# A change to a kernel

A Trainium2 kernel in Tile. Each change is traced through the code before it is run; then its result is given, and at the end why.

## The inputs

From the reference program:

~~~python
D_MODEL = 1024
BATCH = 1
SEQ = 1024
DEPTH = 2
DEC_BATCH = 1
DEC_SEQ = 32
PAST_LEN = 512
CHUNK = 64
N_EVEN = (DEPTH + 1) // 2
N_ODD = DEPTH // 2
PLE_DIM = 256
D_FF = -(-8 * D_MODEL // (3 * 256)) * 256
DEEPNORM_ALPHA = (2 * DEPTH) ** 0.25
DEEPNORM_BETA = (8 * DEPTH) ** -0.25
POOL_WIDTH = D_MODEL // 2
POOL_WINDOWS = (2, 4, 8, 16)
POOL_GROUP = POOL_WIDTH // len(POOL_WINDOWS)
POOL_HIST = max(POOL_WINDOWS) - 1
CONV_WIDTH = D_MODEL // 2
CONV_K = 3
EVEN_PROJ = POOL_WIDTH + 3 * CONV_WIDTH
SGU_WIDTH = D_MODEL // 2
SGU_BLOCK = 128
SGU_GROUPS = 4
SGU_GDIM = SGU_WIDTH // SGU_GROUPS
SSM_INNER = D_MODEL // 2
SSM_HEADDIM = 64
SSM_HEADS = SSM_INNER // SSM_HEADDIM
SSM_GROUPS = 2
SSM_STATE = 128
SSM_CONV_K = 4
SSM_XBC = SSM_INNER + 2 * SSM_GROUPS * SSM_STATE
ODD_PROJ = 2 * SGU_WIDTH + SSM_INNER + SSM_XBC + SSM_HEADS
MIX_WIDTH = D_MODEL
kernel_name = 'hybrid_pool_conv_sgu_ssd_stream_step'
_first_inputs = setup_inputs
~~~

The reference program's inputs, by name, type and shape:

~~~text
x_prompt: float32 [1, 1024, 1024]
x_sample: float32 [1, 32, 1024]
p_prompt: float32 [2, 1, 1024, 256]
p_sample: float32 [2, 1, 32, 256]
state_pool: float32 [1, 1, 15, 512]
state_conv: float32 [1, 1, 2, 512]
state_ssm_conv: float32 [1, 1, 3, 1024]
state_ssm: float32 [1, 1, 8, 64, 128]
w_in_even: float32 [1, 1024, 2048]
pool_mix_w: float32 [1, 4, 128, 128]
pool_scale: float32 [1, 512]
conv_w: float32 [1, 3, 512]
w_out_even: float32 [1, 1024, 1024]
w_in_odd: float32 [1, 1024, 2568]
sgu_w: float32 [1, 4, 128, 128]
sgu_b: float32 [1, 4, 128]
sgu_ln_g: float32 [1, 512]
sgu_ln_b: float32 [1, 512]
ssm_conv_w: float32 [1, 4, 1024]
ssm_conv_b: float32 [1, 1024]
ssm_dt_bias: float32 [1, 8]
ssm_a_log: float32 [1, 8]
ssm_d: float32 [1, 8]
ssm_norm_w: float32 [1, 512]
w_out_odd: float32 [1, 1024, 1024]
ln1_g: float32 [2, 1024]
ln1_b: float32 [2, 1024]
ln2_g: float32 [2, 1024]
ln2_b: float32 [2, 1024]
w_ff1: float32 [2, 1024, 2816]
w_ff3: float32 [2, 1024, 2816]
w_ff2: float32 [2, 2816, 1024]
w_ple: float32 [2, 256, 1024]
w_ple_gate: float32 [2, 1024, 1024]
~~~

## The kernel

This version passes the check below. Parts that the changes do not touch are left out, as marked.

~~~python
from contextlib import ExitStack
import numpy as np
import concourse.bass as bass
from concourse import mybir
F32 = mybir.dt.float32
F32R = mybir.dt.float32r
AF = mybir.ActivationFunctionType
ALU = mybir.AluOpType
PSUM = bass.MemoryType.PSUM
DRAM = bass.MemoryType.DRAM
P = 128
SEQ, DEC = 1024, 32
T = SEQ + DEC
D = 1024
KD = D // P
DFF = 2816
NF = DFF // P
NG = NF // 2
ALPHA = 4.0**0.25
EPS = 1e-5
CH = [(0, 384), (384, 384), (768, 288)]
TH = T // 2
WINDOWS = (2, 4, 8, 16)
DV = 520
UNIT = 2 * DV
LN_A, LN_B, LN_C, LN_D, LN_S = 4.0, 5.0, 2.0, 4.0, 1.0
SSD_US, SGU_US = 6.0, 6.0
WARM = 4
def tok_loc(tt):
    if tt < 6:
        return tt // 3, (tt % 3) * P, P
    if tt < 8:
        return 2, (tt - 6) * P, P
    return 2, 256, DEC
def col(ap, n):
    return ap.unsqueeze(2).to_broadcast([ap.shape[0], ap.shape[1], n])
class Weights:
    AHEAD = 4
    def __init__(self, nc, pool, order):
        self.nc, self.pool, self.count, self.rest = nc, pool, 0, None
        self.made, self.items, self.temps = [], self._make(order), None
    def place(self):
        self.count += 1
        self.rest = None
        return self.pool.tile([P, 2, T], F32R, tag="w", name=f"w{self.count}", bufs=4)
    def half(self):
        if self.rest is None:
            t = self.place()
            self.rest = t[:, :, TH:TH + 512]
            return t[:, :, 0:512]
        t, self.rest = self.rest, None
        return t
    def raw(self, src):
        self.count += 1
        raw = self.pool.tile([P, T], F32, tag="raw", name=f"raw{self.count}", bufs=2)[:, :src.shape[1]]
        self.nc.sync.dma_start(out=raw, in_=src)
        return raw
    def temp(self, n):
        self.count += 1
        return self.temps.tile([P, TH], F32, tag="bf", name=f"bf{self.count}", bufs=5)[:, :n]
    def split(self, t, x):
        hi, lo = t[:, 0, :], t[:, 1, :]
        self.nc.scalar.activation(hi, x, AF.Copy)
        self.nc.vector.tensor_tensor(lo, x, hi.bitcast(F32), op=ALU.subtract)
        return hi, lo
    def sub(self, a, b, op=ALU.subtract):
        t = self.temp(a.shape[1])
        self.nc.vector.tensor_tensor(t, a, b, op=op)
        return t
    def _make(self, order):
        for kind, key, src in order:
            if kind == "steps":
                yield from src()
            elif kind == "unit":
                raw = self.raw(src)
                yield key, 2, self.split(self.place()[:, :, :src.shape[1]], raw)
            elif kind == "22":
                yield key, 1, self.split(self.half(), self.raw(src[1][:, 512:1024]))
            else:
                r0, r1 = (self.raw(v) for v in src)
                a11, a12, a21, a22 = (r[:, h * 512:(h + 1) * 512] for r in (r0, r1) for h in range(2))
                own = lambda x: (key, 1, self.split(self.half(), x))
                if kind != "sums":
                    yield own(a11)
                if kind == "own":
                    yield own(a12)
                s1 = self.sub(a21, a22, ALU.add)
                s2 = self.sub(s1, a11)
                if kind != "own":
                    yield own(s2)
                    yield own(self.sub(a11, a21))
                    yield own(s1)
                if kind == "all":
                    yield own(a12)
                if kind != "sums":
                    yield own(self.sub(a12, s2))
                if kind == "all":
                    yield own(a22)
    def prefetch(self, n=AHEAD):
        while sum(m[1] for m in self.made) < n:
            item = next(self.items, None)
            if item is None:
                return
            self.made.append(item)
    def get(self, *keys):
        while len(self.made) < len(keys):
            self.made.append(next(self.items))
        out = []
        for key in keys:
            k, _, value = self.made.pop(0)
            assert k == key, (k, key)
            out.append(value)
        self.prefetch()
        return out
def plan(a, steps, ple):
    order = []
    def add(name, *ids):
        for i in ids:
            order.append(("unit", (name, i), a[name][i]))
    for layer in range(2):
        if layer == 0:
            add("w_in0", *range(16))
        else:
            for name, n in (("w_xbc", 8), ("w_dv", 4), ("w_u", 4), ("w_z", 4)):
                add(name, *range(n))
        add(f"w_out{layer}", *range(8))
        for f in range(2):
            add(f"w1_{layer}", f)
            add(f"w3_{layer}", f)
        def blocks(kind, g):
            for w in (1, 3):
                order.append((kind, (layer, w, g), [a[f"w{w}_{layer}"][2 * g + i] for i in range(2)]))
        for kind in ("own", "sums", "22"):
            blocks(kind, 1)
        for g in range(2, NG):
            blocks("all", g)
        order.append(("steps", None, lambda layer=layer: steps(layer)))
        order.append(("steps", None, lambda layer=layer: ple(layer)))
# ... lines 139 to 143 left out
    def __init__(self, kernel):
        super().__init__([None] * len(CH))
        self.kernel, self.pieces = kernel, [0] * len(CH)
    def __getitem__(self, c):
        while self.pieces[c] < KD // 2:
            self.kernel.step()
        return super().__getitem__(c)
class Kernel:
    def __init__(self, nc, tc, a):
        self.nc, self.tc, self.a = nc, tc, a
        self.pe_us, self.deferred = 0.0, []
    def defer(self, us, fn):
        self.deferred.append((self.pe_us + us, fn))
    def step(self):
        self.deferred.sort(key=lambda d: d[0])
        self.deferred.pop(0)[1]()
    def flush(self):
        while self.deferred:
            self.step()
    def passed(self, columns):
        self.pe_us += columns / 2400
        while self.deferred and min(d[0] for d in self.deferred) <= self.pe_us:
            self.step()
    def mm3(self, ps, w, sel, x, k, lo, n, first, last):
        nc = self.nc
        wh, wl = w[0][sel], w[1][sel]
        xh, xl = x[0][:, k, lo:lo + n], x[1][:, k, lo:lo + n]
        nc.tensor.matmul(ps, wh, xh, start=first, stop=False)
        nc.tensor.matmul(ps, wl, xh, start=False, stop=False)
        nc.tensor.matmul(ps, wh, xl, start=False, stop=last)
    def bank(self, tag="mm"):
        self.nbank = getattr(self, "nbank", 0) + 1
        return self.psum.tile([P, 512], F32, tag=tag, name=f"{tag}{self.nbank}", bufs=self.psum_bufs[tag])
    def feature_mm(self, w, x, c, kk=KD, sel=None, k0=0):
        n = CH[c][1]
        ps = self.bank()
        for k in range(kk):
            self.mm3(ps[:, :n], w, sel(k), x[c], k0 + k, 0, n, k == 0, k == kk - 1)
        self.passed(3 * kk * n)
        return ps
    @staticmethod
    def in_sel(k):
        return (slice(None), slice(k * P, (k + 1) * P))
    def build(self):
        nc, tc, a = self.nc, self.tc, self.a
        with ExitStack() as ctx:
            const = ctx.enter_context(tc.tile_pool(name="const", bufs=1))
            dram = ctx.enter_context(tc.tile_pool(name="dram", bufs=1, space=DRAM))
            ring = ctx.enter_context(tc.tile_pool(name="ring", bufs=1, side="right"))
# ... lines 193 to 195 left out
            self.stream = const.tile([P, KD, T], F32, name="stream")
# ... lines 197 to 204 left out
            cst = const.tile([P, 3 * P + 64], F32, name="cst")
# ... lines 206 to 208 left out
            prm = const.tile([P, 124], F32, name="prm")
# ... lines 210 to 216 left out
            self.mhalf = const.tile([P, 8], F32, name="mhalf")
            nc.vector.memset(self.mhalf, -0.5)
            self.rD = const.tile([P, 1], F32, name="rD")
# ... lines 220 to 223 left out
            self.spill = dram.tile([P, KD, T], F32, name="spill")
            self.acd = dram.tile([72, P], F32, name="acd")
            self.hidden = [dram.tile([P, 2, 2, NG, TH], F32, name=f"hidden{i}") for i in range(2)]
            for layer in range(2):
                (self.layer1_mixer if layer else self.layer0_mixer)(self.x)
                with ExitStack() as stack:
                    self.hp = stack.enter_context(tc.tile_pool(name=f"h{layer}", bufs=1, reuse_waits="tile"))
                    self.w.temps = self.hp
                    self.tail(layer)
                    self.tp = stack.enter_context(tc.tile_pool(name=f"t{layer}", bufs=1, reuse_waits="tile"))
                    self.psum = stack.enter_context(
                        tc.tile_pool(name=f"psb{layer}", bufs=1, space=PSUM, reuse_waits="tile")
# ... lines 236 to 240 left out
    def operand(self, name, dtype=F32R):
        self.xh, self.xl = (self.const.tile([P, KD, T], dtype, tag=f"x{q}", name=f"x{q}{name}", bufs=1) for q in "hl")
        self.x = [[x[:, :, t0:t0 + n] for x in (self.xh, self.xl)] for t0, n in CH]
    def split(self, x, ks, src):
        nc = self.nc
        nc.scalar.activation(x[0][:, ks, :], src, AF.Copy)
        nc.vector.tensor_tensor(x[1][:, ks, :], src, x[0][:, ks, :].bitcast(F32), op=ALU.subtract)
    def layer0_mixer(self, x):
        nc, tc, a = self.nc, self.tc, self.a
        W = 15 + SEQ + 15 + DEC
        with ExitStack() as ctx:
            mp = ctx.enter_context(tc.tile_pool(name="mix0", bufs=1, reuse_waits="tile"))
            self.psum = ctx.enter_context(
                tc.tile_pool(name="ps0", bufs=1, space=PSUM, reuse_waits="tile")
            )
            self.psum_bufs = {"mm": 6, "ms": 2}
            wg = mp.tile([P, 4, P], F32, name="wg")
            nc.sync.dma_start(out=wg, in_=a["pmix"])
            pool_out = mp.tile([P, 4, 30], F32, name="pool_out")
            conv_out = mp.tile([P, 4, 4], F32, name="conv_out")
            yf = [mp.tile([P, KD, CH[c][1]], F32, tag=f"yf{c}", name=f"yf{c}") for c in range(3)]
# ... lines 262 to 267 left out
            for g0 in (0, 2):
                units = self.w.get(("w_in0", g0), ("w_in0", g0 + 1))
                us = []
                for i in range(2):
                    u = mp.tile([P, W], F32, tag="u", name=f"u{g0 + i}", bufs=2)
# ... lines 273 to 275 left out
                for c, (t0, n) in enumerate(CH):
                    for w, u in zip(units, us):
                        ps = self.feature_mm(w, x, c, sel=self.in_sel)
                        if c < 2:
                            nc.scalar.activation(u[:, 15 + t0:15 + t0 + n], ps[:, :n], AF.Copy)
                        else:
                            nc.scalar.activation(u[:, 15 + t0:15 + SEQ], ps[:, :SEQ - t0], AF.Copy)
                            nc.scalar.activation(u[:, 30 + SEQ:W], ps[:, SEQ - t0:n], AF.Copy)
                for i, u in enumerate(us):
                    g = g0 + i
                    s, step = u, 1
                    while step < WINDOWS[g]:
                        s2 = mp.tile([P, W], F32, tag="s", name=f"s{g}_{step}", bufs=2)
                        nc.vector.tensor_tensor(
                            s2[:, 2 * step - 1:W], s[:, 2 * step - 1:W], s[:, step - 1:W - step], op=ALU.add
                        )
                        s, step = s2, 2 * step
                    d = mp.tile([P, T], F32, tag="d", name=f"d{g}", bufs=2)
                    r = 1.0 / WINDOWS[g]
# ... lines 295 to 300 left out
                    nc.vector.tensor_tensor(d[:, 0:16], d[:, 0:16], u[:, 15:31], op=ALU.subtract)
                    nc.scalar.activation(pool_out[:, g, 0:15], u[:, SEQ:SEQ + 15], AF.Copy)
                    nc.scalar.activation(pool_out[:, g, 15:30], u[:, W - 15:W], AF.Copy)
                    ds.append(d)
                    for c, (t0, n) in enumerate(CH):
                        ps = self.bank("ms")
                        nc.tensor.matmul(ps[:, :n], wg[:, g, :], d[:, t0:t0 + n], start=True, stop=True)
                        nc.scalar.activation(yf[c][:, g, :], ps[:, :n], AF.Copy, scale=self.pscale[:, g:g + 1])
            nc.scalar.dma_start(out=a["o_pool"], in_=pool_out)
            for i in range(4):
                units = self.w.get(*[("w_in0", 4 + 3 * i + j) for j in range(3)])
                chp = mp.tile([P, 4 + T], F32, tag="chp", name=f"chp{i}", bufs=2)
                nc.vector.memset(chp[:, 0:2], 0.0)
                nc.sync.dma_start(out=chp[:, 2 + SEQ:4 + SEQ], in_=a["hconv"][:, i, :])
                for c, (t0, n) in enumerate(CH):
                    pc, ph, pb = (self.feature_mm(w, x, c, sel=self.in_sel) for w in units)
                    cs = mp.tile([P, 384], F32, tag="cs", name=f"cs{i}_{c}", bufs=2)
                    nc.scalar.activation(cs[:, :n], pc[:, :n], AF.Copy)
                    parts = [(0, n, 2 + t0)] if c < 2 else [(0, SEQ - t0, 2 + t0), (SEQ - t0, n, 4 + SEQ)]
                    for s, e, o in parts:
                        nc.vector.tensor_tensor(chp[:, o:o + e - s], ph[:, s:e], cs[:, s:e], op=ALU.mult)
                    m = n if c < 2 else n + 2
                    cv = mp.tile([P, 384], F32, tag="cv", name=f"cv{i}_{c}", bufs=2)
                    nc.scalar.activation(cv[:, :m], chp[:, t0:t0 + m], AF.Copy, scale=self.cw[:, 0, i:i + 1])
                    for k in (1, 2):
                        nc.vector.scalar_tensor_tensor(
# ... lines 327 to 329 left out
                    for s, e, o in parts:
                        v = s if s == 0 else s + 2
                        nc.vector.tensor_tensor(yf[c][:, 4 + i, s:e], pb[:, s:e], cv[:, v:v + e - s], op=ALU.mult)
                nc.scalar.activation(conv_out[:, i, 0:2], chp[:, SEQ:SEQ + 2], AF.Copy)
                nc.scalar.activation(conv_out[:, i, 2:4], chp[:, 2 + T:4 + T], AF.Copy)
            nc.scalar.dma_start(out=a["o_conv"], in_=conv_out)
            for c in range(3):
                for k in range(0, KD, 2):
                    self.split(self.x[c], slice(k, k + 2), yf[c][:, k:k + 2, :])
    def layer1_mixer(self, x):
        nc, tc, a = self.nc, self.tc, self.a
        W = 3 + SEQ + 3 + DEC
        with ExitStack() as ctx:
            mp = ctx.enter_context(tc.tile_pool(name="mix1", bufs=1, reuse_waits="tile"))
            self.psum = ctx.enter_context(
                tc.tile_pool(name="ps1", bufs=1, space=PSUM, reuse_waits="tile")
# ... lines 346 to 348 left out
            row = mp.tile([P, 1560], F32, name="row")
# ... lines 350 to 353 left out
            self.ws = mp.tile([P, 4, P], F32, name="ws")
# ... lines 355 to 359 left out
            cout = mp.tile([P, KD, 6], F32, name="cout")
            self.eal = mp.tile([P, 8], F32, name="eal")
            nc.scalar.activation(self.eal, alog, AF.Exp)
            post = self.acc
            cp = tc.tile_pool(name="conv1", bufs=1, reuse_waits="tile")
            cpool = cp.__enter__()
            ws, pres = {}, {}
            for m, c in [(0, 0), (1, 0), (0, 1), (0, 2), (1, 1), (1, 2)] + [(m, c) for m in range(2, 8) for c in range(3)]:
                if c == 0:
                    (ws[m],) = self.w.get(("w_xbc", m))
                    pres[m] = cpool.tile([P, W], F32, tag="pre", name=f"pre{m}", bufs=2)
# ... lines 371 to 382 left out
                cv = cpool.tile([P, 384], F32, tag="scv", name=f"scv{m}_{c}", bufs=2)
# ... lines 384 to 402 left out
            self.sp = ctx.enter_context(tc.tile_pool(name="scan1", bufs=1, reuse_waits="tile"))
            self.u = [mp.tile([P, 4, CH[c][1]], F32, tag=f"u1{c}", name=f"u1{c}") for c in range(3)]
            self.ys = [mp.tile([P, 512], F32, tag=f"ys{tt}", name=f"ys{tt}") for tt in range(9)]
            self.xb = mp.tile([P, 72], F32, name="xb")
            nc.vector.memset(self.xb, 0.0)
            for (tt, c0), ps in self.token_mm("w_dv", x, DV, [(0, 264), (264, 256)]):
                _, _, L = tok_loc(tt)
                if c0 == 0:
                    v = self.sp.tile([P, 512], F32, tag="tmp", name=f"v{tt}", bufs=3)
# ... lines 412 to 420 left out
            for m in range(4):
                (w,) = self.w.get(("w_u", m))
                for c, (t0, n) in enumerate(CH):
                    ps = self.feature_mm(w, x, c, sel=self.in_sel)
                    g = self.sp.tile([P, 512], F32, tag="tmp", name=f"gu{m}_{c}", bufs=3)
# ... lines 426 to 430 left out
            for (tt, _), ps in self.token_mm("w_z", x, 512, [(0, 512)]):
                c, off, L = tok_loc(tt)
                z = self.sp.tile([P, 512], F32, tag="tmp", name=f"z{tt}", bufs=3)
# ... lines 434 to 445 left out
    def transposed(self, c):
        nc, y = self.nc, self.x[c]
        n = CH[c][1]
        for j in range(4):
            ps = self.bank("ms")
            for tt in range(9):
                cc, off, L = tok_loc(tt)
                if cc == c:
                    nc.tensor.transpose(
                        ps[:, off:off + L], self.ys[tt][:L, j * P:(j + 1) * P], self.ident[:L, :L]
                    )
            nc.scalar.activation(y[0][:, 4 + j, :], ps[:, :n], AF.Copy, scale=self.nw[:, j:j + 1])
            nc.vector.scalar_tensor_tensor(
                out=y[1][:, 4 + j, :], in0=ps[:, :n], scalar=self.nw[:, j:j + 1],
                in1=y[0][:, 4 + j, :].bitcast(F32), op0=ALU.mult, op1=ALU.subtract,
            )
    def token_mm(self, name, x, width, parts):
        nc = self.nc
        jobs = [(tt, c0, cols) for tt in range(9) for c0, cols in parts]
        units = self.w.get(*[(name, i) for i in range(3)])
        def some(job, ps, ks):
            tt, c0, cols = job
            c, off, L = tok_loc(tt)
            for k in ks:
                hi, lo = units[k // 2]
                s = slice((k % 2) * width + c0, (k % 2) * width + c0 + cols)
                xh, xl = x[c][0][:, k, off:off + L], x[c][1][:, k, off:off + L]
                o = ps[:L, :cols]
                nc.tensor.matmul(o, xh, hi[:, s], start=k == 0, stop=False)
                nc.tensor.matmul(o, xh, lo[:, s], start=False, stop=False)
                nc.tensor.matmul(o, xl, hi[:, s], start=False, stop=k == KD - 1)
            self.passed(3 * len(ks) * cols)
        at = 0
        while at < len(jobs):
            n = 3 if at in (0, len(jobs) - 3) else 1
            split = 6 if at == 0 else 4 if n == 3 else KD
            banks = [self.bank() for _ in range(n)]
            for ks in (range(split), range(split, KD))[:1 + (n > 1)]:
                if at == 0 and ks.start:
                    units += self.w.get((name, 3))
                for job, ps in zip(jobs[at:at + n], banks):
                    some(job, ps, ks)
                    if ks.stop == KD:
                        yield job[:2], ps
            at += n
    def softplus(self):
        nc, mp = self.nc, self.mp
        n = 72
        def t(name):
            return mp.tile([P, n], F32, tag=name, name=name)
        e, s, s2, q = t("sp_e"), t("sp_s"), t("sp_s2"), t("sp_q")
        nc.scalar.activation(e, self.xb, AF.Abs)
        nc.scalar.activation(e, e, AF.Exp, scale=-1.0)
        nc.vector.tensor_scalar(out=s, in0=e, scalar1=2.0, scalar2=None, op0=ALU.add)
        nc.vector.reciprocal(s, s)
        nc.vector.tensor_tensor(s, s, e, op=ALU.mult)
        nc.vector.tensor_tensor(s2, s, s, op=ALU.mult)
        nc.vector.tensor_scalar(out=q, in0=s2, scalar1=1.0 / 15, scalar2=None, op0=ALU.mult)
        for i in (13, 11, 9, 7, 5, 3):
            nc.vector.scalar_tensor_tensor(out=q, in0=q, scalar=1.0 / i, in1=s2, op0=ALU.add, op1=ALU.mult)
        nc.vector.scalar_tensor_tensor(out=q, in0=q, scalar=1.0, in1=s, op0=ALU.add, op1=ALU.mult)
        nc.vector.tensor_scalar(out=s, in0=self.xb, scalar1=0.0, scalar2=None, op0=ALU.max)
# ... lines 508 to 515 left out
    def decays(self):
        nc, mp = self.nc, self.mp
        ps = self.bank("ms")
        nc.tensor.matmul(ps[:, 0:64], self.tri, self.dta[:, 0:64], start=True, stop=True)
        nc.tensor.matmul(ps[:DEC, 64:72], self.tri[:DEC, :DEC], self.dta[:DEC, 64:72], start=True, stop=True)
        self.acum, self.ea = (mp.tile([P, 72], F32, tag=name, name=name) for name in ("acum", "ea"))
# ... lines 522 to 525 left out
        ps = self.bank("ms")
        nc.tensor.transpose(ps[:72, :P], self.acum, self.ident)
        rows = mp.tile([72, P], F32, name="acrows")
# ... lines 529 to 531 left out
    def ssd(self, tt):
# ... lines 533 to 537 left out
        def t(shape, tag, bufs=1):
            return self.sp.tile([P, *shape], F32, tag=tag, name=f"{tag}_{tt}", bufs=bufs)
        eb = t([8, P], "eb", 2)
        E = eb[:, :, :L]
# ... lines 542 to 544 left out
        E = E[:L]
# ... lines 546 to 567 left out
        bt = t([256], "bt", 2)
        nc.scalar.activation(bt[:L, :], cb[:L, 0:256], AF.Copy)
        E4 = eb[:L].rearrange("p (g r) t -> p g r t", g=2)[:, :, :, :L]
        cbm = t([2, P], "cbm")[:L, :, :L]
# ... lines 572 to 580 left out
    def ssd_out(self, tt, eb, xdt, xend, xD, bt, dcy):
# ... lines 582 to 586 left out
        def t(shape, tag, bufs=1):
            return self.sp.tile([P, *shape], F32, tag=tag, name=f"{tag}_{tt}", bufs=bufs)
# ... lines 589 to 597 left out
        nc.vector.tensor_tensor(y[:L], xD[:L], yi3, op=ALU.add)
        if h0 is not None:
            yo = self.bank("ms")
            for g in range(2):
# ... lines 602 to 615 left out
        h1 = t([8, 64], "h", 2)
        if h0 is None:
            nc.vector.tensor_copy(h1, sb3)
        else:
# ... lines 620 to 627 left out
    def gate(self, tt, z):
        nc = self.nc
        _, _, L = tok_loc(tt)
        y, z = self.ys[tt][:L, :], z[:L, :]
        def t(shape, tag, bufs=1):
            return self.sp.tile([P, *shape], F32, tag=tag, name=f"{tag}_{tt}", bufs=bufs)
# ... lines 634 to 642 left out
        for g in range(2):
            s = slice(g * 256, (g + 1) * 256)
            nc.scalar.activation(y[:, s], y[:, s], AF.Copy, scale=r[:L, g:g + 1])
    def sgu(self, tt, v):
        nc, a = self.nc, self.a
        c, off, L = tok_loc(tt)
        v = v[:L, :]
        st = self.sp.tile([P, 6], F32, tag="vst", name=f"vst{tt}", bufs=2)
        mv = self.sp.tile([P, 2], F32, tag="vmv", name=f"vmv{tt}", bufs=2)
# ... lines 652 to 663 left out
    def sgu_out(self, tt, v):
        nc = self.nc
        c, off, L = tok_loc(tt)
        ps = self.bank("ms")
        for g in range(4):
            nc.tensor.matmul(
                ps[:, g * L:(g + 1) * L], v[:, g * P:(g + 1) * P], self.ws[:L, g, :L], start=True, stop=True
            )
        ps3 = ps[:, :4 * L].rearrange("p (g t) -> p g t", g=4)
        nc.vector.tensor_tensor(self.u[c][:, :, off:off + L], ps3, self.bs[:, :, :L], op=ALU.add)
    def tail(self, layer):
        nc, tc = self.nc, self.tc
        with ExitStack() as ctx:
            self.lp = ctx.enter_context(tc.tile_pool(name=f"lna{layer}", bufs=1, reuse_waits="tile"))
            self.psum = ctx.enter_context(
                tc.tile_pool(name=f"psa{layer}", bufs=1, space=PSUM, reuse_waits="tile")
            )
            self.psum_bufs = {"mm": 6, "ms": 2}
            for g in range(layer, 2):
                units = self.w.get(*[(f"w_out{layer}", 4 * g + i) for i in range(4)])
                x = self.down(units, self.x, [4 * g + k for k in range(4)], 4, g == 0, 2 * layer if g else None)
            h = self.pair("c", layer, 0)
            ws = [self.w.get((f"w1_{layer}", f), (f"w3_{layer}", f)) for f in range(2)]
            for c, (t0, n) in enumerate(CH):
                for f in range(2):
                    pa, pb = (self.feature_mm(w, x, c, sel=self.in_sel) for w in ws[f])
                    hc = h[:, f, t0:t0 + n]
                    nc.scalar.activation(hc, pa[:, :n], AF.Silu)
                    nc.vector.tensor_tensor(hc, hc, pb[:, :n], op=ALU.mult)
            self.flush()
            self.keep(layer, 0, h)
    def pair(self, tag, layer, g):
        return self.hp.tile([P, 2, T], F32, tag=tag, name=f"{tag}{layer}_{g}")
    def keep(self, layer, g, h):
        for f in range(2):
            self.nc.sync.dma_start(
                out=self.hidden[layer][:, f, :, g, :], in_=h[:, f, :].rearrange("p (a t) -> p a t", a=2)
            )
    def up(self, layer):
        nc = self.nc
        t1, t2, t3 = (
            [t[:, o:o + 4, :] for o in (0, 4)] for t in (self.area(f"t{i}", f"sum{layer}", F32R) for i in (1, 2, 3))
        )
        lo, up, h1, h2 = slice(0, 4), slice(4, 8), slice(0, TH), slice(TH, T)
        b11, b21, b22, t4 = (
            [x[:, k, t] for x in (self.xh, self.xl)] for k, t in ((lo, h1), (up, h1), (up, h2), (lo, h2))
        )
        self.ops = {1: b11, 2: b21, 3: b22, 4: t4, 5: t1, 6: t2, 7: t3}
        self.begin(layer)
        last = self.block_sums(t1, t2, t3, t4)
        s, h = self.pair("s", layer, 1), self.pair("c", layer, 1)
        for dst, w in ((s, 1), (h, 3)):
            p1 = self.product((layer, w, 1), 1)
            for m, t in ((0, 0), (1, 0), (0, 1)):
                nc.scalar.activation(self.block(dst, m, t), p1, AF.Copy)
            self.add(dst, (0, 0), self.product((layer, w, 1), 2))
            self.add(dst, (0, 1), self.product((layer, w, 1), 3))
        for dst, w in ((s, 1), (h, 3)):
            p6 = self.product((layer, w, 1), 6)
            self.add(dst, (0, 1), p6)
            self.add(dst, (1, 0), p6)
            last(w - 1)
            self.add(dst, (1, 0), self.product((layer, w, 1), 7))
            last(w)
            p5 = self.product((layer, w, 1), 5)
            self.add(dst, (0, 1), p5)
            self.add(dst, (1, 1), p5, (1, 0))
        for dst, w in ((s, 1), (h, 3)):
            self.add(dst, (1, 0), self.product((layer, w, 1), 4))
            self.act(dst, s if w == 3 else None)
        self.keep(layer, 1, h)
        for g in range(2, NG):
            s = self.pair("s", layer, g)
            self.quad((layer, 1, g), s, None)
            h = self.pair("c", layer, g)
            self.quad((layer, 3, g), h, s, g == NG - 1)
            self.keep(layer, g, h)
    def area(self, tag, name, dtype=F32):
        return self.tp.tile([P, 8, TH], dtype, tag=tag, name=f"{tag}{name}", bufs=1)
    def block_sums(self, t1, t2, t3, t4):
        st, w = self.stream, self.w
        def split(parts, k, x):
            hi, lo = (p[:, k, :] for p in parts)
            self.nc.scalar.activation(hi, x, AF.Copy)
            self.nc.vector.tensor_tensor(lo, x, hi.bitcast(F32), op=ALU.subtract)
        b = [[st[:, i, t:t + TH] for i in (k, k + 4) for t in (0, TH)] for k in range(4)]
        for k, (b11, b12, b21, b22) in enumerate(b):
            x = w.sub(b22, b12)
            split(t3, k, x)
            split(t2, k, w.sub(x, b11, ALU.add))
        for k, (b11, b12, b21, b22) in enumerate(b):
            split(t1, k, w.sub(b12, b11))
        def last(k):
            b11, b12, b21, b22 = b[k]
            hi, lo = (v[:, k, :].bitcast(F32) for v in t2)
            split(t4, k, w.sub(w.sub(b21, hi), lo))
        return last
    def product(self, key, i):
        nc, x = self.nc, self.ops[i]
        (w,), ps = self.w.get(key), self.quads()
        for k in range(4):
            ks = slice(k * P, (k + 1) * P)
            for j, (q, r) in enumerate(((0, 0), (1, 0), (0, 1))):
                for a in range(2):
                    nc.tensor.matmul(
                        ps[:, a, :TH // 2], w[q][:, ks], x[r][:, k, a * TH // 2:(a + 1) * TH // 2],
                        start=k == 0 and j == 0, stop=k == 3 and j == 2,
                    )
        self.passed(12 * TH)
        return ps[:, :, :TH // 2]
    @staticmethod
    def block(dst, m, t):
        return dst[:, m, t * TH:(t + 1) * TH].rearrange("p (a t) -> p a t", a=2)
    def add(self, dst, at, ps, to=None):
        self.nc.vector.tensor_tensor(self.block(dst, *at), self.block(dst, *(to or at)), ps, op=ALU.add)
    def act(self, dst, gate):
        nc = self.nc
        for m, t in ((1, 1), (0, 0), (0, 1), (1, 0)):
            x = self.block(dst, m, t)
            if gate is None:
                nc.scalar.activation(x, x, AF.Silu)
            else:
                nc.vector.tensor_tensor(x, x, self.block(gate, m, t), op=ALU.mult)
    def quad(self, key, dst, gate, last=False):
        nc = self.nc
        nc.scalar.activation(self.block(dst, 0, 0), self.product(key, 1), AF.Copy)
        self.add(dst, (0, 1), self.product(key, 6), (0, 0))
        if last:
            self.load(1)
        self.add(dst, (1, 0), self.product(key, 7), (0, 1))
        if last:
            self.load(2)
        p5 = self.product(key, 5)
        if last:
            self.load(3)
        self.add(dst, (0, 1), p5)
        self.add(dst, (1, 1), p5, (1, 0))
        self.add(dst, (0, 0), self.product(key, 2))
        self.add(dst, (0, 1), self.product(key, 3))
        self.add(dst, (1, 0), self.product(key, 4))
        self.act(dst, gate)
    def quads(self):
        self.nbank = getattr(self, "nbank", 0) + 1
        return self.psum.tile([P, 2, 512], F32, tag="q", name=f"q{self.nbank}", bufs=self.psum_bufs["q"])
    ORDER = (1, 7, 6, 4, 5, 2, 3)
    def begin(self, layer):
        tiles = self.tiles = {}
        tags = "t2", "t3", "t1"
        def find(name):
            if name not in tiles:
                if name in tags:
                    tiles[name] = self.area(name, f"down{layer}")
                else:
                    self.operand(f"down{layer}", F32)
                    tiles["xh"], tiles["xl"] = self.xh, self.xl
            return tiles[name]
        def rows(spec):
            return [
                ("x" + q, k + i, slice(t * TH, (t + 1) * TH)) for q, k, t, n in spec for i in range(n)
            ]
        def row(i):
            return tags[i // 8], i % 8, slice(0, TH)
        self.find = find
        self.places = {
            "b1": [row(2 * j) for j in range(NG)],
            "y": [row(2 * j + 1) for j in range(NG)],
            "b12": rows([("h", 0, 0, 4), ("l", 0, 0, 4), ("h", 4, 0, 2), ("l", 4, 0, 1)]),
            "b22": rows([("h", 4, 1, 4), ("l", 4, 1, 4), ("h", 0, 1, 2), ("l", 0, 1, 1)]),
            "z": rows([("h", 6, 0, 2), ("l", 6, 0, 2), ("h", 2, 1, 2), ("l", 2, 1, 2), ("l", 5, 0, 1), ("l", 1, 1, 1)])
            + [row(22)],
        }
# ... lines 835 to 838 left out
        self.raws, queue = {}, []
        def load(due, at, name, src, j, n):
            def go():
                if at is None:
                    raw = self.w.raw(src[:, j:j + n, :].rearrange("p j m -> p (j m)"))
                    for i in range(n):
                        self.raws[name, j + i] = raw[:, i * 512:(i + 1) * 512]
                    return
                cols = src.shape[2]
                where = self.places[at][j:j + n]
                tile, row, tok = where[0]
                if n == 2 and where[1][0] == tile and where[1][2] == tok:
                    step = where[1][1] - row
                    out = find(tile)[:, row:row + step + 1:step, tok][:, :, :cols]
                    self.nc.sync.dma_start(out=out, in_=src[:, j:j + 2, :])
                else:
                    for i, (tile, row, tok) in enumerate(where):
                        self.nc.sync.dma_start(out=find(tile)[:, row, tok][:, :cols], in_=src[:, j + i, :])
            queue.append((due, go))
        for j in range(0, NG, 2):
# ... lines 859 to 866 left out
        for first, what in ((22, (None,)), (33, ("b1", None)), (55, ("y",))):
            for j in range(0, NG, 2):
                n = min(2, NG - j)
                for at in what:
                    name = {"b1": "b21", "y": "12", None: "22"}[at]
                    src = moving[name] if name[0] == "b" else weight[name]
                    load(10 + first + j - (5 if at is None else 10), at, name, src, j, n)
        self.queue = sorted(queue, key=lambda q: q[0])
    def load(self, now):
        while self.queue and self.queue[0][0] <= now:
            self.queue.pop(0)[1]()
    def steps(self, layer):
        nc, w = self.nc, self.w
        def at(name, j):
            tile, row, tok = self.places[name][j]
            r = self.find(tile)[:, row, tok]
            return r[:, 0:512] if name in "yz" else r
        def to(out, a, b, op=ALU.subtract):
            nc.vector.tensor_tensor(out, a, b, op=op)
            return out
        for i in self.ORDER:
            for j in range(NG):
                b1, b12, b22, y, z = (at(n, j) for n in ("b1", "b12", "b22", "y", "z"))
                place = w.place()
                t, s = place[:, :, 0:TH], place[:, :, TH:TH + 512]
                if i == 1:
                    x, v = b1, y
                elif i == 7:
                    x, v = to(b12, b22, b12), to(z, y, z)
                elif i == 6:
                    x, v = to(b12, b12, b1, ALU.add), to(z, self.raws["22", j], z)
                elif i == 4:
                    x, v = w.sub(b1, b12), self.raws["22", j]
                elif i == 5:
                    x, v = w.sub(b22, b12), w.sub(z, y, ALU.add)
                elif i == 2:
                    x, v = b1, y
# ... lines 904 to 906 left out
                if i == 2:
                    to(y, y, z)
                yield (layer, i, j), 2, (t, s)
    def final(self, layer):
        nc, st = self.nc, self.stream
# ... lines 912 to 914 left out
        def out(i, t, m):
            return st[:, 4 * i + m, t * TH:(t + 1) * TH].rearrange("p (a t) -> p a t", a=2)
# ... lines 917 to 919 left out
        for i in self.ORDER:
            ps = [self.quads() for _ in range(4)]
            groups = [(0, 1)] + [(j,) for j in range(2, NG - 2)] + [(NG - 2, NG - 1)]
            for js in groups:
                self.load(10 + self.step_no)
                self.step_no += len(js)
                ops = self.w.get(*[(layer, i, j) for j in js])
                for _ in range(min(2, len(later))):
                    later.pop(0)()
                for m in range(4):
                    ms = slice(m * P, (m + 1) * P)
                    for j, (x, v) in zip(js, ops):
                        for n, (q, r) in enumerate(((0, 0), (1, 0), (0, 1))):
                            for a in range(2):
                                nc.tensor.matmul(
                                    ps[m][:, a, :TH // 2], v[q][:, ms], x[r][:, a * TH // 2:(a + 1) * TH // 2],
                                    start=j == 0 and n == 0, stop=j == NG - 1 and n == 2,
                                )
                    self.passed(3 * TH * len(js))
                    if js[-1] < NG - 1:
                        continue
                    p = ps[m][:, :, :TH // 2]
                    for b in begins.get(i, ()):
                        o = out(*b, m)
                        nc.vector.scalar_tensor_tensor(out=o, in0=o, scalar=ALPHA, in1=p, op0=ALU.mult, op1=ALU.add)
                    for b in adds.get(i, ()):
                        o = out(*b, m)
                        nc.vector.tensor_tensor(o, o, p, op=ALU.add)
                    if i == 1:
                        nc.scalar.activation(u[:, m], p, AF.Copy)
                    if i == 7:
                        nc.scalar.activation(u7[:, m], p, AF.Copy)
                    if i == 6:
                        nc.vector.tensor_tensor(u[:, m], u[:, m], p, op=ALU.add)
                    if i == 3 and m == 0:
                        self.operand(f"gate{layer}")
                        self.done2 = [0, 0]
                    if i == 3 and m == 1:
                        self.norm2(layer, 0)
                        self.passed(0)
            def plus(o, a, b):
                later.append(lambda: nc.vector.tensor_tensor(o, a, b, op=ALU.add))
# ... lines 962 to 971 left out
            if i == 2:
                assert not later
                later += [lambda m=m: self.sums2(0, (m,)) for m in range(8)]
        def second():
            self.sums2(1, range(8))
            self.defer(LN_A, lambda: self.norm2(layer, 1))
        self.then = second
    def sums2(self, t, ms):
        nc = self.nc
        S, Q, *sq = (self.row(i) for i in (0, 2, 4, 6))
        for m in ms:
# ... lines 983 to 985 left out
            if m == 0:
                z0 = z
                continue
            if m == 1:
                z0 = self.stream[:, 0, t * TH:(t + 1) * TH]
            nc.vector.tensor_tensor(S, z0 if m == 1 else S, z, op=ALU.add)
            nc.vector.tensor_tensor(Q, Q, o, op=ALU.add)
    def norm2(self, layer, t):
        tok = slice(t * TH, (t + 1) * TH)
        x = [v[:, :, tok] for v in (self.xh, self.xl)]
        self.norm(
            2 * layer + 1, t, [self.row(i) for i in (0, 2)], self.stream[:, :, tok], x, TH, self.done2,
            0, [self.row(i) for i in (8, 10, 22, 23, 4, 6)],
        )
    def evacuate(self, c, m, ps, first):
        nc, acc = self.nc, self.acc[c][:, m, :]
        if first:
            nc.vector.scalar_tensor_tensor(out=acc, in0=acc, scalar=ALPHA, in1=ps, op0=ALU.mult, op1=ALU.add)
        else:
            nc.vector.tensor_tensor(acc, acc, ps, op=ALU.add)
    def ple(self, layer):
        out = []
        for f in range(2):
            t = self.w.place() if f else self.hp.tile([P, 2, T], F32R, tag="c", name=f"c{layer}p")
            out.append(self.w.split(t, self.w.raw(self.a["pT"][layer][:, f, :])))
        yield ("p", layer), 2, out
    def embed(self, layer):
        nc, a = self.nc, self.a
        (pe,) = self.w.get(("p", layer))
        rows = [*range(1, 22, 2), *range(12, 21, 2)]
        def token_half(x, k, t, b):
            return [v[:, k, t * TH + b * TH // 2:t * TH + (b + 1) * TH // 2] for v in x]
        for m in range(KD):
            if m % 4 == 0:
                (w,) = self.w.get((f"w_ple{layer}", m // 4))
            for t in range(2):
                ps = self.quads()
                for k in range(2):
                    o = (k * 4 + m % 4) * P
                    for i, (q, r) in enumerate(((0, 0), (1, 0), (0, 1))):
                        for b in range(2):
                            nc.tensor.matmul(
                                ps[:, b, :TH // 2], w[q][:, o:o + P], pe[k][r][:, t * TH + b * TH // 2:t * TH + (b + 1) * TH // 2],
                                start=k == 0 and i == 0, stop=k == 1 and i == 2,
                            )
                self.passed(6 * TH)
                nc.scalar.activation(
                    self.row(rows[2 * m + t]).rearrange("p (a t) -> p a t", a=2), ps[:, :, :TH // 2], AF.Copy
                )
        dst = self.spill if layer == 0 else a["o_y"]
        for t in range(2):
# ... lines 1037 to 1040 left out
            for m in range(KD):
                (w,) = self.w.get((f"w_gate{layer}", m))
                ps = self.quads()
                for k in range(KD):
                    ks = slice(k * P, (k + 1) * P)
                    for i, (q, r) in enumerate(((0, 0), (1, 0), (0, 1))):
                        for b in range(2):
                            nc.tensor.matmul(
                                ps[:, b, :TH // 2], w[q][:, ks], token_half((self.xh, self.xl), k, t, b)[r],
                                start=k == 0 and i == 0, stop=k == KD - 1 and i == 2,
                            )
                self.passed(3 * KD * TH)
# ... lines 1053 to 1060 left out
            if layer == 0:
                tok = slice(t * TH, (t + 1) * TH)
                x = [v[:, :, tok] for v in (self.xh, self.xl)]
                for k in range(0, KD, 2):
                    self.split(x, slice(k, k + 2), self.stream[:, k:k + 2, tok])
    def products(self, ps, units, src, ks, c, m, js):
        kk, n = len(ks), CH[c][1]
        mm = 8 // kk
        for j in js:
            o = (j * mm + m % mm) * P
            self.mm3(
                ps[:, :n], units[m // mm], (slice(None), slice(o, o + P)), src[c], ks[j], 0, n, j == 0, j == kk - 1
            )
        self.passed(3 * len(js) * n)
    def down(self, units, src, ks, kk, first, ln=None):
        mm = 8 // kk
        out = Later(self)
        for c, (t0, n) in enumerate(CH):
            S = None
            for ui, w in enumerate(units):
# ... lines 1081 to 1085 left out
                if ln is not None:
                    S = self.sums(ln, c, ui, S)
# ... lines 1088 to 1091 left out
    def sums(self, ln, c, i, S):
        nc = self.nc
        n = CH[c][1]
        def t(tag):
            return self.lp.tile([P, 2, 384], F32, tag=tag, name=f"{tag}{ln}_{c}_{i}", bufs=2)[:, :, :n]
# ... lines 1097 to 1109 left out
    def norm(self, ln, c, S, acc, x, n, done, wait=LN_A, rows=None):
# ... lines 1111 to 1114 left out
        def stats(st, i):
            for j, o in enumerate(tiles):
                nc.tensor.matmul(
                    st[:, nt * i + j:nt * i + j + 1], S[i][:, o:o + P], self.rD, start=True, stop=True
                )
        def first():
            st = self.quads()[:, 0, :] if rows else self.bank("ms")
            stats(st, 0)
            self.defer(LN_S, lambda: second(st))
        def second(st):
            stats(st, 1)
            sm = lp.tile([P, 2, nt], F32, tag="sm", name=f"sm{ln}_{c}", bufs=2)
            rn = lp.tile([P, 2, nt], F32, tag="rn", name=f"rn{ln}_{c}", bufs=2)
# ... lines 1128 to 1135 left out
            for i in range(2):
                for j in range(0, nt, 3):
# ... lines 1138 to 1140 left out
                    else:
                        d = lp.tile([P, 3 * P], F32, tag=f"dg{i}", name=f"dg{ln}_{c}_{i}", bufs=1)
# ... lines 1143 to 1148 left out
        def spread(ps, dg, t, end):
            t0 = t
            while t < end:
                tail = t >= full * P
                j = full if tail else t // P
                upto = min(end, n if tail else min(full, j // 3 * 3 + 3) * P)
                o = t - tiles[j] + j % 3 * P
                nc.tensor.matmul(
                    ps[:, t - t0:upto - t0], self.ones, dg[j // 3][:, o:o + upto - t], start=True, stop=True
                )
                t = upto
# ... lines 1160 to 1188 left out
def _units(w, kk, perm=None):
    K, M = w.shape
    mm = 8 // kk
    v = w.reshape(K // (P * kk), kk, P, M // (P * mm), mm, P)
    v = v.transpose(0, 3, 2, 1, 4, 5).reshape(-1, P, kk * mm * P)
    return v if perm is None else v[perm]
def _cols(v):
    v = v.reshape(*v.shape[:-1], v.shape[-1] // P, P)
    return np.moveaxis(v, -1, 0)
def _layout(i):
    f = {}
    def feat(x):
        return x.T.reshape(-1, P, x.shape[0]).transpose(1, 0, 2)
# ... lines 1202 to 1213 left out
    def paired(w):
        return w.reshape(4, 2, P, -1).transpose(0, 2, 1, 3).reshape(4, P, -1)
# ... lines 1216 to 1254 left out
_OUTS = {
# ... lines 1256 to 1258 left out
def kernel(**inputs):
# ... lines 1260 to 1265 left out
    for name, v in arrays.items():
        a[name] = nc.dram_tensor(name, v.shape, F32, kind="ExternalInput").ap()
    for name, shape in _OUTS.items():
        a[name] = nc.dram_tensor(name, shape, F32, kind="ExternalOutput").ap()
# ... lines 1270 to 1272 left out
    def rows(v):
        return np.ascontiguousarray(v.transpose(2, 1, 0)).reshape(v.shape[2], -1)
# ... lines 1275 to 1282 left out
~~~

## The check

Each version is built for the chip and then run in the instruction-level simulator with its race detector on. The run must end, and the outputs must be finite and agree with the reference within bounds. A version can fail by a data race, a semaphore race, a deadlock, NaN or inf, wrong values, a read of memory that it has not written, or a refusal by the build. The simulator fills memory that was never written with NaN and refuses most reads of bytes that still belong to an earlier tile. Tile gives a tile its slot at its first write; tiles of one tag take their slots in the order in which the code first writes them, while other ready work may be reordered; a deadlock over slots is found when the kernel is built. The race detector takes semaphore waits and drains, with what follows from them, as order. Queue order serves between TensorE's matmuls and transposes, except in the row-tile case below; on another engine it does not order a compute instruction's write after an earlier compute instruction's read, whatever the distance. It also counts as data races, when nothing orders them, two engines on one PSUM bank and 32-partition quadrant, reads included; two matmuls from different row tiles of one tiling mode into one bank and quadrant; and two Pool instructions in which different Q7 cores both read or both write the same 16 partitions, the cores being counted from each operand's start partition. A wait on an engine's compute instruction covers its earlier compute instructions. Most reads of SBUF or PSUM bytes last written under another tensor's name are refused, padding included.

## Change 1, to the kernel above

~~~diff
--- before.py
+++ after.py
@@ -82,20 +82,21 @@
                 own = lambda x: (key, 1, self.split(self.half(), x))
                 if kind != "sums":
                     yield own(a11)
-                if kind == "own":
                     yield own(a12)
                 s1 = self.sub(a21, a22, ALU.add)
                 s2 = self.sub(s1, a11)
-                if kind != "own":
-                    yield own(s2)
-                    yield own(self.sub(a11, a21))
+                if kind == "own":
+                    yield own(self.sub(a12, s2))
+                    continue
+                yield own(s2)
+                if kind == "all":
                     yield own(s1)
-                if kind == "all":
-                    yield own(a12)
-                if kind != "sums":
-                    yield own(self.sub(a12, s2))
-                if kind == "all":
-                    yield own(a22)
+                yield own(self.sub(a11, a21))
+                if kind == "sums":
+                    yield own(s1)
+                    continue
+                yield own(self.sub(a12, s2))
+                yield own(a22)
     def prefetch(self, n=AHEAD):
         while sum(m[1] for m in self.made) < n:
             item = next(self.items, None)
@@ -715,7 +716,7 @@
         for dst, w in ((s, 1), (h, 3)):
             p1 = self.product((layer, w, 1), 1)
             for m, t in ((0, 0), (1, 0), (0, 1)):
-                nc.scalar.activation(self.block(dst, m, t), p1, AF.Copy)
+                self.copy(dst, (m, t), p1)
             self.add(dst, (0, 0), self.product((layer, w, 1), 2))
             self.add(dst, (0, 1), self.product((layer, w, 1), 3))
         for dst, w in ((s, 1), (h, 3)):
@@ -729,8 +730,10 @@
             self.add(dst, (0, 1), p5)
             self.add(dst, (1, 1), p5, (1, 0))
         for dst, w in ((s, 1), (h, 3)):
+            gate = s if w == 3 else None
             self.add(dst, (1, 0), self.product((layer, w, 1), 4))
-            self.act(dst, s if w == 3 else None)
+            for at in ((1, 1), (0, 0), (0, 1), (1, 0)):
+                self.act(dst, at, gate)
         self.keep(layer, 1, h)
         for g in range(2, NG):
             s = self.pair("s", layer, g)
@@ -758,50 +761,62 @@
             hi, lo = (v[:, k, :].bitcast(F32) for v in t2)
             split(t4, k, w.sub(w.sub(b21, hi), lo))
         return last
-    def product(self, key, i):
+    def product(self, key, i, ps=None):
         nc, x = self.nc, self.ops[i]
-        (w,), ps = self.w.get(key), self.quads()
+        (w,), add = self.w.get(key), ps is not None
+        ps = ps if add else self.quads()
         for k in range(4):
             ks = slice(k * P, (k + 1) * P)
             for j, (q, r) in enumerate(((0, 0), (1, 0), (0, 1))):
                 for a in range(2):
                     nc.tensor.matmul(
                         ps[:, a, :TH // 2], w[q][:, ks], x[r][:, k, a * TH // 2:(a + 1) * TH // 2],
-                        start=k == 0 and j == 0, stop=k == 3 and j == 2,
+                        start=not add and k == 0 and j == 0, stop=k == 3 and j == 2, skip_group_check=add,
                     )
         self.passed(12 * TH)
-        return ps[:, :, :TH // 2]
+        return ps
     @staticmethod
     def block(dst, m, t):
         return dst[:, m, t * TH:(t + 1) * TH].rearrange("p (a t) -> p a t", a=2)
+    @staticmethod
+    def used(ps):
+        return ps[:, :, :TH // 2]
+    def copy(self, dst, at, ps):
+        self.nc.scalar.activation(self.block(dst, *at), self.used(ps), AF.Copy)
     def add(self, dst, at, ps, to=None):
-        self.nc.vector.tensor_tensor(self.block(dst, *at), self.block(dst, *(to or at)), ps, op=ALU.add)
-    def act(self, dst, gate):
-        nc = self.nc
-        for m, t in ((1, 1), (0, 0), (0, 1), (1, 0)):
-            x = self.block(dst, m, t)
-            if gate is None:
-                nc.scalar.activation(x, x, AF.Silu)
-            else:
-                nc.vector.tensor_tensor(x, x, self.block(gate, m, t), op=ALU.mult)
+        self.nc.vector.tensor_tensor(
+            self.block(dst, *(to or at)), self.block(dst, *at), self.used(ps), op=ALU.add
+        )
+    def act(self, dst, at, gate, ps=None):
+        nc, x = self.nc, self.block(dst, *at)
+        src = x if ps is None else self.used(ps)
+        if gate is None:
+            nc.scalar.activation(x, src, AF.Silu)
+        else:
+            nc.vector.tensor_tensor(x, src, self.block(gate, *at), op=ALU.mult)
     def quad(self, key, dst, gate, last=False):
-        nc = self.nc
-        nc.scalar.activation(self.block(dst, 0, 0), self.product(key, 1), AF.Copy)
-        self.add(dst, (0, 1), self.product(key, 6), (0, 0))
+        u = self.product(key, 1)
+        self.copy(dst, (0, 0), u)
+        self.add(dst, (0, 0), self.product(key, 2))
+        self.act(dst, (0, 0), gate)
+        self.product(key, 6, u)
+        self.copy(dst, (0, 1), u)
+        v = self.product(key, 5)
+        self.copy(dst, (1, 1), v)
         if last:
             self.load(1)
-        self.add(dst, (1, 0), self.product(key, 7), (0, 1))
+        self.product(key, 7, u)
+        self.add(dst, (1, 1), u)
+        self.act(dst, (1, 1), gate)
         if last:
             self.load(2)
-        p5 = self.product(key, 5)
+        self.product(key, 3, v)
+        self.add(dst, (0, 1), v)
+        self.act(dst, (0, 1), gate)
         if last:
             self.load(3)
-        self.add(dst, (0, 1), p5)
-        self.add(dst, (1, 1), p5, (1, 0))
-        self.add(dst, (0, 0), self.product(key, 2))
-        self.add(dst, (0, 1), self.product(key, 3))
-        self.add(dst, (1, 0), self.product(key, 4))
-        self.act(dst, gate)
+        self.product(key, 4, u)
+        self.act(dst, (1, 0), gate, u)
     def quads(self):
         self.nbank = getattr(self, "nbank", 0) + 1
         return self.psum.tile([P, 2, 512], F32, tag="q", name=f"q{self.nbank}", bufs=self.psum_bufs["q"])
~~~

### Trace

1. The hunks, in diff order.
 - `_make`: changes the yield order of block weights (tag "w" halves, tag "bf" temps, tag "raw").
 - `up`: p1 evacuation goes through `self.copy`; the closing `act` becomes a loop over four blocks with `gate`.
 - `product`: optional `ps`, `start=not add and ...`, `skip_group_check=add`; returns the whole [P,2,512] tile.
 - New `used` and `copy`; `add` has new operand positions; `act` takes one block and an optional PSUM source.
 - `quad`: a new order of products, with PSUM tiles `u` and `v` accumulated across products; `load(1..3)` moved.

2. Does the weight order match the consumption?
 - Kind "own" yields a11, a12, a12-s2, then continues. `up` asks for products 1, 2, 3 per w: three keys of one (layer, w, 1), in the old order.
 - Kind "sums" yields s2, a11-a21, s1, for products 6, 7, 5: unchanged.
 - Kind "all" yields a11, a12, s2, s1, a11-a21, a12-s2, a22. The new `quad` runs 1, 2, 6, 5, 7, 3, 4. Under the old mapping (6 is s2, 7 is a11-a21, 5 is s1, 2 is a12, 3 is a12-s2, 4 is a22) every position agrees. The key assert cannot see a swap, but none exists.

3. Can temps, raws or halves deadlock?
 - Temps of "all" are still s1, s2, a11-a21, a12-s2: four, first written in that sequence, with 5 slots.
 - Here s1 is last read before a11-a21 is formed, and s2 is last read by the third sub. Nothing is held longer than the block.
 - Halves: 4 places give 8 halves. `get` for item c prefetches to c+4, whose place previously held items around c-4 and c-3, already multiplied by issued matmuls. Raw tiles are still released by a22, last as before.

4. `product` with an existing `ps`.
 - TH/2 = 264 fp32 columns, 1056 bytes, inside one 2048-byte bank for each `a`. The fresh product starts both banks at k=0, j=0, so the bits are set over 264 columns.
 - A later product has `start=False` for every matmul. The Trainium skill's PSUM page says that a matmul without `first_mm` adds where the bit is set, and that engine reads and writes do not alter the bits. So `u` becomes P1+P6 on the second use.
 - Is the write ordered after the ScalarE copy of `u`? Both accesses are to the same tile, and Tile tracks the write after read. The Trainium skill does not say how `skip_group_check` acts; the earlier group was closed by `stop=k == 3 and j == 2`, so no open group is disturbed.

5. PSUM slots in `quad`.
 - Tiles are u (1), a temporary (2), v (5). `final` holds four quads at once, and four of 2 banks fill the 8 banks, so "q" has four slots.
 - At v three are live at most. The next quad's u takes a fourth slot, and its second tile takes the one freed by the P2 add. No tile waits on a later-issued reader.

6. Algebra of `quad`, with new `add(dst, at, ps)` and no `to`.
 - (0,0) = P1+P2. (0,1) = P1+P6. (1,1) = P5, then u = P1+P6+P7 is added. v = P5+P3 is added to (0,1). (1,0) is taken from u = P1+P6+P7+P4.
 - Old: (0,0) = P1+P2; (0,1) = P1+P6+P5+P3; (1,1) = P1+P6+P7+P5; (1,0) = P1+P6+P7+P4. All four agree. Silu or the gate product is applied once per block; the gated case reads one PSUM input and one SBUF input, which VectorE may do.

7. Loads in the last quad. Ops are 6 on t2, 7 on t3, 5 on t1. `load(1)` follows 6 and 5, `load(2)` follows 7, `load(3)` follows 5 and 3. With tags listed "t2", "t3", "t1", each area's last product precedes its load on the reading that load n claims area n. The due values are partly left out, but Tile would order issued readers before a claim in any case.

8. The rewritten `add`, operand by operand.
 - Old: `tensor_tensor(self.block(dst, *at), self.block(dst, *(to or at)), ps, ...)`. Output is `at`, input is `to`.
 - New: `tensor_tensor(self.block(dst, *(to or at)), self.block(dst, *at), self.used(ps), ...)`. Output is `to`, input is `at`. The output comes first, as in `tensor_tensor(lo, x, hi.bitcast(F32), ...)`.
 - Are there callers with `to`? `quad` has none left. `up` keeps, as a context line, `self.add(dst, (1, 1), p5, (1, 0))`.

9. Who writes block (1,1) in `up` before that line? Take layer 0, dst = s, name "s0_1".
 - The p1 loop copies to `((0, 0), (1, 0), (0, 1))`.
 - P2 goes to (0,0), P3 to (0,1), P6 to (0,1) and (1,0), P7 to (1,0), P5 to (0,1).
 - None touches (1,1), which is `dst[:, 1, 528:1056]`.
 - The old call wrote (1,1) from (1,0). The new call reads (1,1) and writes (1,0) = (1,1)+P5.

10. Could the bytes have been filled otherwise? `pair` makes a fresh tile, tag "s", in pool "h0"; s0_1 is the first of that tag printed. The columns 528 to 1055 of its second row hold either memory never written or bytes of an earlier pool such as "mix0". Neither was written under the name s0_1, so the read is illegitimate either way. The same holds for h, named "c0_1": c0_0 filled that row, but under another name.

11. Further consequence: (1,0) would lose P1+P6+P7, and `act(dst, (1, 1), gate)` would read (1,1) unwritten again. These come later than the VectorE read.

12. Weighing. The weight order, PSUM accumulation and `quad` algebra all close. The swapped roles in `add` meet an unchanged four-argument caller in `up`, executed in layer 0 before any `quad`, on every schedule. The forecast is a read of block (1,1) of s0_1 that nothing has written; NaN or wrong values could only follow it.

Verdict before the run: it reads memory that it has not written, or goes out of bounds (chance of passing: 2 in 100).

### Result

The version read memory that it had not written, or went out of bounds.

~~~text
RuntimeError: Attempt to read data for sbuf tensor s0_1_3010 (id: 173) accessed memory that's potentially conflicting with
  - yf1_135 (line 262, 
~~~

## Trying a fix

Steps 8 to 10 found it: `s0_1_3010` is `s0_1`, whose unwritten block (1,1) still holds `yf1_135` bytes from "mix0"; the message is cut after "line 262,". `add` must write `at`. Separately, `product(key, 5)` prefetches the first `steps` item, so `load(1)` must precede it.

~~~diff
--- before.py
+++ after.py
@@ -786,5 +786,5 @@
     def add(self, dst, at, ps, to=None):
         self.nc.vector.tensor_tensor(
-            self.block(dst, *(to or at)), self.block(dst, *at), self.used(ps), op=ALU.add
+            self.block(dst, *at), self.block(dst, *(to or at)), self.used(ps), op=ALU.add
         )
     def act(self, dst, at, gate, ps=None):
@@ -802,8 +802,8 @@
         self.product(key, 6, u)
         self.copy(dst, (0, 1), u)
+        if last:
+            self.load(1)
         v = self.product(key, 5)
         self.copy(dst, (1, 1), v)
-        if last:
-            self.load(1)
         self.product(key, 7, u)
         self.add(dst, (1, 1), u)
~~~

Block (1,1) is again written from (1,0). In the last quad, the fourth `get` leaves three halves, so prefetch makes step j=0, which reads rows 0 and 1 of t2; they must be loaded first. Product 6 is t2's last reader, so the earlier `load(1)` likely claims a finished area. Slot counts stay as they were. The remaining risk is the left-out due values and accumulation into closed PSUM groups. Chance of passing: 87 in 100.

The patched version passed the check.

The run confirms that the two edits together pass; the patched version was not run on a chip. The `add` edit cures the reported read, and the change's new products and weight order stay. The `load(1)` hunk was not tested alone. "must precede it" rests partly on left-out due values: the printed prefetch reads `b1` and `y` in product 5's `get`, but that `load(1)` fills them is inferred. No other place to mend shows.

## Why change 1 failed

The deciding rule is the checker's refusal to read bytes of an earlier tile, and the missing write follows from the code. Before the change, the four-argument call in `up` was itself the first write of (1,1), and its input (1,0) was already full.

A chip would be harmed too: by the code's arithmetic, (1,0) would get leftover bytes plus P5, and (1,1) would never get its sum (not run).

The trace in hindsight. The forecast was right. Steps 8 to 10 decided it, and they hold. Step 10 left open whether the bytes were fresh or an earlier pool's; the message settles it as an earlier pool's.

Step 3 is false where it says s2 is "last read by the third sub": the calls form s1, s2, a11-a21, a12-s2, so the fourth reads s2 last.

Step 5's four slots are inferred from `final`, since the printed lines omit the "q" count. Step 7 weighs only earlier readers of each area and leaves out the reads that `steps` makes through `prefetch` in product 5's `get`, before `load(1)`. It also rests partly on left-out due values. The patched version has `load(1)` before product 5, so its pass does not test the placement that step 7 accepts.

The pass supports the weight order, the accumulation in `u` and `v`, and the slots, in the simulator only.

To carry over. When a helper's optional position changes from source to destination, check every remaining caller that passes it, including unchanged lines, and ask who wrote the block that each call now reads.
